# A change to a kernel

A Trainium2 kernel in Tile. Each change is traced through the code before it is run; then its result is given, and at the end why.

## The inputs

From the reference program:

~~~python
D_MODEL = 1024
BATCH = 1
SEQ = 128
DEPTH = 2
DEC_BATCH = 1
DEC_SEQ = 256
PAST_LEN = 128
GRID_W = 64
NA_HEADS = 8
NA_DH = 64
NA_ROWS = 8
NA_COLS = 16
NA_QCOL_BLOCK = 16
NA_KCOL_BLOCK = 32
DIFF_HEADS = 4
DIFF_DH = 64
RET_HEADS = 8
RET_DH = 64
RET_CHUNK = 128
LRU_WIDTH = 512
LRU_BLOCKS = 8
LRU_CONV = 4
LRU_C = 8.0
N_BRANCH = 4
BRANCH_W = 512
D_FF = 4 * D_MODEL
ROPE_BASE = 10000.0
QUERY_BLOCK = 128
EPS = 1e-6
NEG_INF = -1e30
NA_W = NA_HEADS * NA_DH
DIFF_QK_W = 2 * DIFF_HEADS * DIFF_DH
DIFF_V_W = DIFF_HEADS * 2 * DIFF_DH
RET_W = RET_HEADS * RET_DH
IN_WIDTHS = (NA_W, NA_W, NA_W, DIFF_QK_W, DIFF_QK_W, DIFF_V_W, RET_W, RET_W, RET_W, RET_W, LRU_WIDTH, LRU_WIDTH, N_BRANCH * D_MODEL)
IN_WIDTH = sum(IN_WIDTHS)
kernel_name = "hybrid_flow_backbone_ctx_prefix_step"
~~~

The reference program's inputs, by name, type and shape:

~~~text
x_prompt: float32 [1, 128, 1024]
x_sample: float32 [1, 256, 1024]
cache_na_k: float32 [1, 2, 8, 128, 64]
cache_na_v: float32 [1, 2, 8, 128, 64]
cache_diff_k: float32 [1, 2, 2, 4, 128, 64]
cache_diff_v: float32 [1, 2, 4, 128, 128]
state_ret_fwd: float32 [1, 2, 8, 64, 64]
state_ret_bwd: float32 [1, 2, 8, 64, 64]
state_lru_fwd: float32 [1, 2, 512]
state_lru_bwd: float32 [1, 2, 512]
c: float32 [1, 1024]
c_ctx: float32 [1024]
ada_w: float32 [2, 1024, 6144]
ada_b: float32 [2, 6144]
norm_mix_pre: float32 [2, 1024]
norm_mix_post: float32 [2, 1024]
norm_ffn_pre: float32 [2, 1024]
norm_ffn_post: float32 [2, 1024]
w_in: float32 [2, 1024, 10240]
na_rpb: float32 [2, 8, 15, 31]
diff_lq1: float32 [2, 64]
diff_lk1: float32 [2, 64]
diff_lq2: float32 [2, 64]
diff_lk2: float32 [2, 64]
diff_norm: float32 [2, 128]
ret_theta_fwd: float32 [2, 8]
ret_theta_bwd: float32 [2, 8]
ret_norm: float32 [2, 512]
lru_conv_w: float32 [2, 4, 512]
lru_conv_b: float32 [2, 512]
lru_wa_fwd: float32 [2, 8, 64, 64]
lru_ba_fwd: float32 [2, 512]
lru_wx_fwd: float32 [2, 8, 64, 64]
lru_bx_fwd: float32 [2, 512]
lru_lam_fwd: float32 [2, 512]
lru_wa_bwd: float32 [2, 8, 64, 64]
lru_ba_bwd: float32 [2, 512]
lru_wx_bwd: float32 [2, 8, 64, 64]
lru_bx_bwd: float32 [2, 512]
lru_lam_bwd: float32 [2, 512]
w_branch: float32 [2, 4, 512, 1024]
w_out: float32 [2, 1024, 1024]
mlp_w1: float32 [2, 1024, 4096]
mlp_w2: float32 [2, 4096, 1024]
~~~

## The kernel

This version passes the check below. Parts that the changes do not touch are left out, as marked.

~~~python
import math
from contextlib import ExitStack
import numpy as np
import concourse.bass as bass
import concourse.tile as tile
from concourse import mybir
from concourse._compat import with_exitstack
F32 = mybir.dt.float32
F32R = mybir.dt.float32r
AF = mybir.ActivationFunctionType
ALU = mybir.AluOpType
PSUM = bass.MemoryType.PSUM
DRAM = bass.MemoryType.DRAM
# ... lines 14 to 19 left out
C_ID, C_ROT, C_MASK, C_COS, C_SIN, C_REL, C_IO, C_ZF, C_ZB, C_END = (
    0, 128, 256, 320, 576, 832, 1216, 1472, 1473, 1474)
R_MIX, R_FFN, R_CB, R_CW, R_BAF, R_BXF, R_LF, R_BAB, R_BXB, R_LB, R_SF, R_SB, R_RN, R_DN, R_END = (
    0, 8, 16, 20, 36, 40, 44, 48, 52, 56, 60, 64, 68, 72, 73)
def shape_constants():
    t = np.zeros((128, C_END), np.float32)
# ... lines 26 to 33 left out
    kc = np.arange(64)[None, :]
    start = np.clip(qc - 8, 0, 48)
    t[:, C_MASK:C_MASK + 64] = np.where((kc >= start) & (kc < start + 16), 0.0, -1e30)
# ... lines 37 to 50 left out
def hybrid_flow_kernel(ctx: ExitStack, tc: tile.TileContext, I, O):
    nc = tc.nc
    cp = ctx.enter_context(tc.tile_pool(name="cp", bufs=1))
    wp = ctx.enter_context(tc.tile_pool(name="wp", bufs=1))
    sp = ctx.enter_context(tc.tile_pool(name="sp", bufs=1))
# ... lines 56 to 61 left out
    mm = nc.tensor.matmul
    BUFS = {"raw": 2, "wh": 3, "wl": 3}
    def wtile(shape, dt, tag):
        return wp.tile(shape, dt, tag=tag, name=tag, bufs=BUFS[tag])
    def stile(shape, tag, bufs, dt=F32):
        return sp.tile(shape, dt, tag=tag, name=tag, bufs=bufs)
    def ctile(tag):
        return stile([128, 392], tag, 4)
    def tmp():
        return stile([128, 392], "tmp", 9)
    def half():
        return stile([128, 512], "half", 4)
    def big():
        return stile([128, 1024], "big", 4)
    def small(n, tag="small", bufs=24):
        return stile([128, n], tag, bufs)
    def bank(tag="y"):
        return ps.tile([128, 512], F32, tag=tag, name=tag, bufs=6 if tag == "y" else 2)
# ... lines 80 to 86 stand in the diff
    def transpose(out, in_, n=128):
        nc.tensor.transpose(out, in_, ident[0:n, 0:n])
    condT = cp.tile([128, KT, 32], F32, name="condT")
    dve.memset(condT, 0.0)
    pt = bank()
    transpose(pt[:, 0:16], rp[0:16], 16)
    th = small(16)
# ... lines 94 to 97 left out
    mhalf = cp.tile([128, 8], F32, name="mhalf")
# ... lines 99 to 105 left out
    def x_src(l, t):
        if l == 0:
            return I["x_prompt"][0] if t == 0 else I["x_sample"][0, (t - 1) * 128:t * 128]
        return xscr[t * 128:(t + 1) * 128]
    xscr = dp.tile([NTOK, D], F32, name="xscr")
    def load_x(l):
        xs = []
        for t in range(3):
            x = big()
# ... lines 115 to 126 stand in the diff
                                ("lru_lam_bwd", R_LB, 4), ("state_lru_fwd", R_SF, 4), ("state_lru_bwd", R_SB, 4),
                                ("ret_norm", R_RN, 4), ("diff_norm", R_DN, 1)):
                s = I[n]
                s = s[0, l] if n.startswith("state") else s[l]
                if n == "lru_conv_w":
                    s = s.rearrange("i (r c) -> (i r) c", c=128)
# ... lines 133 to 145 stand in the diff
        for d, n in enumerate(("ret_theta_fwd", "ret_theta_bwd")):
            s = I[n]
            nc.scalar.dma_start(thv[:, :, d], bass.AP(tensor=s.tensor, offset=s.offset, ap=[[0, 128], [8, 2], [1, 8]]))
        dl = half().rearrange("p (i l c) -> p i l c", i=4, l=2)
        for i, n in enumerate(("diff_lq1", "diff_lk1", "diff_lq2", "diff_lk2")):
            s = I[n]
            nc.scalar.dma_start(dl[:, i], bass.AP(tensor=s.tensor, offset=s.offset, ap=[[0, 128], [64, 2], [1, 64]]))
# ... lines 153 to 159 left out
        for l in range(DEPTH):
            for d, row in enumerate((R_LF, R_LB)):
                lam = pps[l][:, row:row + 4]
# ... lines 163 to 189 left out
        lp = cp.tile([128, 48], F32, name="lp")
# ... lines 191 to 195 left out
        junk = tmp()[:, 0:64]
        for l in range(DEPTH):
            for c in range(2):
                dve.tensor_mul(junk, dl[:, 2 * c, l], dl[:, 2 * c + 1, l])
                dve.tensor_reduce(e2[:, 2 * l + c:2 * l + c + 1], junk, mybir.AxisListType.X, ALU.add)
        pool.tensor_tensor(e2, ec[:, 0:4], e2, op=ALU.pow)
        yield
        for l in range(DEPTH):
            pp = pps[l]
            li = 0.8 - 0.6 * math.exp(-0.3 * l)
            nlam = cp.tile([128, 1], F32, name=f"nlam{l}")
            dve.tensor_sub(nlam, e2[:, 2 * l + 1:2 * l + 2], e2[:, 2 * l:2 * l + 1])
            dve.tensor_scalar(nlam, nlam, -li, None, op0=ALU.add)
            hb = cp.tile([128, 24], F32, name=f"hb{l}")
            dve.tensor_scalar(hb, pp[:, R_BAF:R_BAF + 24], 0.5, None, op0=ALU.mult)
            dn = cp.tile([128, 1], F32, name=f"dn{l}")
            dve.tensor_scalar(dn, pp[:, R_DN:R_DN + 1], 1.0 - li, None, op0=ALU.mult)
            rn = cp.tile([128, 4], F32, name=f"rn{l}")
            dve.tensor_scalar(rn, pp[:, R_RN:R_RN + 4], 0.5, None, op0=ALU.mult)
            lg = lp[:, 16 * l:16 * l + 16].rearrange("p (d h) -> p d h", d=2)
            lgc = cp.tile([128, 2, 4], F32, name=f"lgc{l}")
            dve.tensor_copy(lgc[0:64], lg[0:64, :, 0::2])
            dve.tensor_copy(lgc[64:128], lg[64:128, :, 1::2])
            nlb = cp.tile([128, 8], F32, name=f"nlb{l}")
            dve.tensor_scalar(nlb, lg[:, 1], -1.0, None, op0=ALU.mult)
            zt = cp.tile([128, 8, 2], F32, name=f"zt{l}")
            for d, col in enumerate((C_ZF, C_ZB)):
                dve.tensor_scalar(zt[:, :, d], lg[:, d], cst[:, col:col + 1], None, op0=ALU.mult)
            act(zt, zt, AF.Exp)
# ... lines 225 to 234 stand in the diff
    LA = 2
    side, active, stream = [], [], []
    def add_load(src, view, pieces):
        ld = dict(src=src, view=view, pieces=[], raw=None, left=len(pieces))
        for sl, dims, fn, pre in pieces:
            ld["pieces"].append(dict(load=ld, sl=sl, dims=dims, fn=fn, pre=pre, op=None, whole=False))
        loads.append(ld)
    def issue_loads(n):
        while state["load"] < min(n, len(loads)):
            i = state["load"]
            if i >= BUFS["raw"] and loads[i - BUFS["raw"]]["left"]:
                break
            ld = loads[i]
            raw = wtile([128, 2048], F32, "raw")
            ld["raw"] = ld["view"](raw)
            nc.sync.dma_start(ld["raw"], ld["src"])
            state["load"] += 1
    def prepare(i):
        while state["split"] <= min(i, len(stream) - 1):
            p = stream[state["split"]]
            ld = p["load"]
            if ld["raw"] is None:
                issue_loads(state["load"] + 1)
# ... lines 258 to 261 left out
            else:
# ... lines 263 to 265 left out
                act(hi, s, AF.Copy)
# ... lines 267 to 270 left out
        issue_loads(len(loads))
    def later(gen, tag, gap=0, wait=2):
        side.append((state["slot"] + wait, gap, gen, tag))
    def step_side():
        while side and state["slot"] >= side[0][0] and state["slot"] - state["last"] >= side[0][1]:
            active.append(side.pop(0)[2:])
# ... lines 277 to 284 left out
    def run_stream():
        stream.extend(p for ld in loads for p in ld["pieces"])
        i = 0
        while i < len(stream):
            p = stream[i]
            prepare(i + LA)
            if p["pre"]:
                p["pre"]()
# ... lines 293 to 301 left out
        return (sp.tile([128, KT, NTOK], F32R, tag="hh", name="hh"), sp.tile([128, KT, NTOK], F32R, tag="hl", name="hl"))
    def halves(v):
        return v[:, 0:512], v[:, 512:1024]
    def sum_squares(parts, in_psum):
        ss = small(2)
        act(half(), parts[0], AF.Square, accum_out=ss[:, 0:1])
        if in_psum:
            act(half(), parts[1], AF.Square, accum_out=ss[:, 1:2])
        else:
            dve.scalar_tensor_tensor(half(), parts[1], 1.0, parts[1], op0=ALU.mult, op1=ALU.mult, accum_out=ss[:, 1:2])
# ... lines 312 to 318 left out
    def post_norm(x, t, y, G):
# ... lines 320 to 325 left out
        d = half()
# ... lines 327 to 329 left out
        d = half()
# ... lines 331 to 333 left out
    def pre_norm(x, t, H, AB, tag):
# ... lines 335 to 339 left out
        hh, hl = H
        xn = [half() for _ in range(2)]
        dve.tensor_scalar(xn[0], x[:, 0:512], r, None, op0=ALU.mult)
        act(xn[1], x[:, 512:1024], AF.Copy, scale=r)
        yield
        ps_ = [bank(tag) for _ in range(2)]
# ... lines 346 to 350 left out
        dst = slice(t * 128, (t + 1) * 128)
        for n in range(2):
            p = ps_[n]
            hf = half()
            for j in range(4):
                k = n * 4 + j
                s = slice(j * 128, (j + 1) * 128)
# ... lines 358 to 362 left out
            act(hh[:, n * 4:n * 4 + 4, dst], hv, AF.Copy)
            dve.tensor_sub(hl[:, n * 4:n * 4 + 4, dst], hv, hh[:, n * 4:n * 4 + 4, dst])
            yield
    def weave(gens, offsets, at, ended):
        alive = set(range(len(gens)))
        s = 0
        while alive:
            if s in at:
                at[s]()
            for g in sorted(alive):
                if s >= offsets[g] and next(gens[g], "end") == "end":
                    alive.remove(g)
                    if ended:
                        ended[g]()
            s += 1
    def until(g, n):
        for _ in range(n):
            next(g)
            yield
# ... lines 382 to 384 left out
    def add_ada(l, g, done, now):
        st = {}
        def start():
            br, pr = half(), half()
            dve.memset(br, 0.0)
            dve.memset(pr, 1.0)
            for q in range(2):
                nc.scalar.dma_start(br[q::32], I["ada_b"][l, g * 2048:(g + 1) * 2048].rearrange("(g c) -> g c", g=4))
                if g:
                    gain = I["norm_mix_post" if g == 1 else "norm_ffn_post"][l].rearrange("(g c) -> g c", g=2)
# ... lines 395 to 397 left out
        def piece(k):
            def fn(raw):
                if k == 0:
                    st["acc"] = bank()
                if k == (0 if now else KT - 3):
                    start()
                for c in range(4):
                    mm(st["acc"][32 * c:32 * c + 32], condT[:, k], raw[:, c * 512:(c + 1) * 512],
                       start=k == 0, stop=k == KT - 1, tile_position=(0, 32 * c))
                if k == KT - 1:
                    R = stile([128, 512], "R", 2) if g else half()
                    dve.tensor_add(R, st["acc"], st["br"])
                    dve.tensor_mul(R, R, st["pr"])
                    def finish():
                        p = bank()
                        for j in range(4):
                            transpose(p[:, j * 128:(j + 1) * 128], R[:, j * 128:(j + 1) * 128])
                        mod = stile([128, 4, 4, 2], "mod", 4)
# ... lines 416 to 420 left out
                    if now:
                        for _ in finish():
                            pass
                    else:
                        later(finish(), "ada")
            return fn
        for k in range(KT):
            src = I["ada_w"][l, k * 128:(k + 1) * 128, g * 2048:(g + 1) * 2048]
            add_load(src, lambda raw: raw, [(None, None, piece(k), None)])
    def scale_cols(mod, c0, pp, row):
        A = stile([128, KT, 2], "A", 2)
        sc = mod[:, c0:c0 + 2].rearrange("p g j q -> p (g j) q")
        for q in range(2):
            dve.scalar_tensor_tensor(A[:, :, q], sc[:, :, q], 1.0, pp[:, row:row + 8], op0=ALU.add, op1=ALU.mult)
        return A
    def gain_tiles(R, r0):
        G = []
        for q in range(2):
            g = []
            for n in range(2):
                t = stile([128, 512], "v", 6)
                s = R[r0 + 32 * n + q:r0 + 32 * n + q + 1, :]
                nc.sync.dma_start(t, bass.AP(tensor=s.tensor, offset=s.offset, ap=[list(s.ap[0]), [0, 128], [1, 512]]))
                g.append(t)
            G.append(g)
        return G
    def triple(p, pairs):
        n = len(pairs)
        for i, (ah, al, bh, bl) in enumerate(pairs):
            mm(p, ah, bh, start=i == 0, stop=False)
            mm(p, ah, bl, start=False, stop=False)
            mm(p, al, bh, start=False, stop=i == n - 1)
    def add_proj_cm(l, c0, n, H, evac, pre=None):
        def piece(i):
            def fn(hi, lo):
                p = bank("mm")[:, 0:NTOK]
# ... lines 457 to 460 left out
        for i in range(0, n, 2):
            src = I["w_in"][l][:, c0 + i * 128:c0 + i * 128 + 256].rearrange("(k p) c -> p k c", p=128)
            add_load(src, lambda raw: raw.rearrange("p (k c) -> p k c", k=KT),
                     [((lambda v, s=s: v[:, :, s * 128:(s + 1) * 128]),
                       (lambda t: t.rearrange("p (k c) -> p k c", k=KT)),
                       piece(i + s), pre if i + s == 0 else None) for s in range(2)])
    def add_proj_tm(l, c0, H, evac, pre=None):
        st = {}
        def part(kq, t, hi, lo):
            hh, hl = H()
            if kq == 0:
                st[t] = bank()
            tk = slice(t * 128, (t + 1) * 128)
            p = st[t]
            for kk in range(2):
                k = kq * 2 + kk
                mm(p, hh[:, k, tk], hi[:, kk], start=k == 0, stop=False)
                mm(p, hl[:, k, tk], hi[:, kk], start=False, stop=False)
                mm(p, hh[:, k, tk], lo[:, kk], start=False, stop=k == KT - 1)
# ... lines 480 to 486 left out
        for khalf in range(2):
            src = I["w_in"][l][khalf * 512:(khalf + 1) * 512, c0:c0 + 512].rearrange("(k p) c -> p k c", p=128)
            add_load(src, lambda raw: raw.rearrange("p (k c) -> p k c", k=4),
                     [((lambda v, s=s: v[:, 2 * s:2 * s + 2]), (lambda t: t.rearrange("p (k c) -> p k c", k=2)),
                       piece(khalf * 2 + s), pre if khalf + s == 0 else None) for s in range(2)])
        return part
    def add_layer(l):
        S = {}
        P = lambda k: LP[l][k]
        def vtile():
            return stile([128, 512], "v", 6)
        def heads(v, n):
            return v.rearrange("p (h d) -> p h d", h=n)
        def v_evac(name, out=None, n=8):
            S[name] = [None] * 3
            def ev(t, p):
                v = vtile()
                act(v, p, AF.Copy)
                S[name][t] = v
                if t == 0 and out is not None:
                    nc.scalar.dma_start(out.rearrange("h t d -> t h d"), heads(v, n))
            return ev
# ... lines 509 to 530 stand in the diff
            for j in range(4):
                transpose(p[:, j * 128:(j + 1) * 128], tiles[j][:, 0:128])
            ko = half()
            act(ko, p, AF.Copy)
            n = 8 // len(outs)
            for i, o in enumerate(outs):
                nc.scalar.dma_start(o, heads(ko[:, i * (512 // len(outs)):(i + 1) * (512 // len(outs))], n))
            yield
        def softmax_stats(sc, W):
            nm = small(1)
            dve.tensor_reduce(nm, sc, mybir.AxisListType.X, ALU.max, negate=True)
            e = tmp()[:, 0:W]
# ... lines 543 to 548 left out
        def rope(x):
            p = bank()[:, 0:256]
            mm(p, rot, x[:, 128:384], start=True, stop=True)
            a = tmp()[:, 0:256]
            pool.tensor_tensor(a, x[:, 128:384], cst[:, C_COS:C_COS + 256], op=ALU.mult)
            b = tmp()[:, 0:256]
            dve.tensor_mul(b, p, cst[:, C_SIN:C_SIN + 256])
            dve.tensor_add(x[:, 128:384], a, b)
        def rope_task(x):
            rope(x)
            yield
        def dq_evac(i, p):
# ... lines 561 to 566 stand in the diff
            act(t[:, 0:NTOK], p, AF.Copy)
            S["dk"][i] = t
# ... lines 569 to 575 stand in the diff
        def diff_head(h):
            pr, rb = h // 2, 64 * (h % 2)
            js = (pr, 2 + pr)
            rs = slice(rb, rb + 64)
            q = [S["dq"][j] for j in js]
            k = [S["dk"][j] for j in js]
            at = big()
            atv = at[:, 0:768].rearrange("p (b t c) -> p b t c", b=3, t=2)
# ... lines 584 to 590 left out
            def sample(t):
                er = []
                for c in range(2):
                    s = bank()[:, 0:384]
                    lq = q[c][rs, 128 + 128 * t:256 + 128 * t]
                    mm(s[:, 0:256], lq, k[c][rs, 128:384], start=True, stop=True)
                    mm(s[:, 256:384], lq, S["dctx"][0][rs, js[c]], start=True, stop=True)
                    er.append(softmax_stats(s, 384))
                return combine(er, 384)
            def put(a, t):
                p = bank()
                for b in range(3):
                    transpose(p[:, b * 128:(b + 1) * 128], a[:, b * 128:(b + 1) * 128])
                act(atv[:, :, t], p[:, 0:384].rearrange("p (b c) -> p b c", b=3), AF.Copy)
# ... lines 605 to 608 left out
            s = bank()
            er = []
            for c in range(2):
                mm(s[:, c * 128:(c + 1) * 128], q[c][rs, 0:128], k[c][rs, 0:128], start=True, stop=True)
            for c in range(2):
                er.append(softmax_stats(s[:, c * 128:(c + 1) * 128], 128))
            ap = combine(er, 128)
# ... lines 616 to 621 stand in the diff
            yield
            o = bank()[:, 0:384]
            hs = slice(h * 128, (h + 1) * 128)
            vs = [S["dv"][1], S["dv"][2], S["dctx"][1]]
            mm(o[:, 0:128], at[:, 768:896], S["dv"][0][:, hs], start=True, stop=True)
            for t in range(2):
                for b in range(3):
                    mm(o[:, 128 + t * 128:256 + t * 128], atv[:, b, t], vs[b][:, hs], start=b == 0, stop=b == 2)
            ss = small(3)
            for r in range(3):
                act(tmp()[:, 0:128], o[:, r * 128:(r + 1) * 128], AF.Square, accum_out=ss[:, r:r + 1])
            rr = rstd_(ss, 3, 128)
# ... lines 634 to 639 stand in the diff
                transpose(p[:, r * 128:(r + 1) * 128], on[:, r * 128:(r + 1) * 128])
            y = q[h % 2][:, 0:384]
            act(y, p, AF.Copy, scale=P("dn"))
            S["yB"][h] = y
            yield
        S["yB"] = [None] * 4
        S["yfree"] = True
        S["xd"], S["gg"], S["yD"] = [None] * 4, [None] * 4, [None] * 4
        NL = 386
        def lx_evac(j, p):
            xp = tmp()
# ... lines 651 to 653 left out
            act(xp[:, 1:129], p[:, 0:128], AF.Copy)
            act(xp[:, 131:387], p[:, 128:384], AF.Copy)
            xd = ctile("setB_x")
            cw = lambda i: P("pp")[:, R_CW + 4 * i + j:R_CW + 4 * i + j + 1]
            dve.tensor_scalar(xd[:, 0:NL], xp[:, 0:NL], cw(0), P("pp")[:, R_CB + j:R_CB + j + 1], op0=ALU.mult, op1=ALU.add)
            for i in range(1, 4):
                dve.scalar_tensor_tensor(xd[:, 0:NL], xp[:, i:NL + i], cw(i), xd[:, 0:NL], op0=ALU.mult, op1=ALU.add)
            S["xd"][j] = xd
        def lg_evac(j, p):
            g = ctile("setB_g")
            gv = g[:, 0:NTOK]
            act(gv, p, AF.Copy)
            a = tmp()[:, 0:NTOK]
            act(a, p, AF.Square)
            dve.tensor_scalar(a, a, 0.044715, 1.0, op0=ALU.mult, op1=ALU.add)
            pool.tensor_tensor(a, a, gv, op=ALU.mult)
            act(a, a, AF.Tanh, scale=GELU_C)
            dve.scalar_tensor_tensor(gv, a, 1.0, gv, op0=ALU.add, op1=ALU.mult)
            S["gg"][j] = g
# ... lines 673 to 688 stand in the diff
            for d in range(2):
                base = 12 * d
# ... lines 691 to 697 stand in the diff
                kl = P("kl")[:, d, j:j + 1]
                L, u = ths
                dve.tensor_scalar(L, L, kl, kl, op0=ALU.mult, op1=ALU.add)
                dve.scalar_tensor_tensor(u, u, 1.0, xd, op0=ALU.add, op1=ALU.mult)
                a = tmp()[:, 0:NL]
                act(a, L, AF.Exp)
                act(L, L, AF.Tanh)
                sq = tmp()[:, 0:NL]
                pool.tensor_tensor(sq, a, a, op=ALU.mult)
                dve.scalar_tensor_tensor(L, sq, 1.0, L, op0=ALU.add, op1=ALU.mult)
                A.append(a)
                U.append(u)
                Sq.append(L)
# ... lines 711 to 714 left out
            for d in range(2):
# ... lines 716 to 718 left out
                st = P("pp")[:, (R_SF, R_SB)[d] + j:(R_SF, R_SB)[d] + j + 1]
                for s, init in ((slice(0, 128), 0.0), (slice(130, 386), st)):
# ... lines 721 to 724 left out
                hs.append(h)
            pool.tensor_copy(hst[:, j:j + 1], hs[0][:, 127:128])
            pool.tensor_copy(hst[:, 4 + j:5 + j], hs[1][:, 0:1])
            gg = S["gg"][j]
            for s, o in ((slice(0, 128), slice(0, 128)), (slice(130, 386), slice(128, 384))):
                pool.tensor_tensor(hs[0][:, s], hs[0][:, s], hs[1][:, s], op=ALU.add)
                dve.scalar_tensor_tensor(gg[:, o], hs[0][:, s], 0.5, gg[:, o], op0=ALU.mult, op1=ALU.mult)
# ... lines 732 to 737 stand in the diff
                act(ho, p[0:8, 0:128], AF.Copy)
                nc.scalar.dma_start(O["lru_f"][0, l].rearrange("(r c) -> r c", c=128), ho[0:4])
                nc.scalar.dma_start(O["lru_b"][0, l].rearrange("(r c) -> r c", c=128), ho[4:8])
                yield
        S["rq"], S["rk"], S["sg"], S["yC"] = [None] * 4, [None] * 4, [None] * 4, [None] * 4
        def rg_evac(j, p):
            g = ctile("setA_g")
            gv = g[:, 0:NTOK]
            a = tmp()[:, 0:NTOK]
# ... lines 747 to 753 stand in the diff
        def rk_evac(j, p):
# ... lines 755 to 765 stand in the diff
        def ret_pair(j):
            q, k = S["rq"][j], S["rk"][j]
            v = S["rv"]
            Dm = []
            for hh in range(2):
                h = 2 * j + hh
                a = tmp()[:, 0:384]
                rel = cst[:, C_REL:C_REL + 384]
# ... lines 774 to 776 left out
                Dm.append(a)
            qx = []
            io = cst[:, C_IO:C_IO + 256]
            for d in range(2):
                e = tmp()[:, 0:256]
                act(e, io if d == 0 else io[:, ::-1], AF.Exp, scale=P("lgc")[:, d, j:j + 1])
                pool.tensor_tensor(e, e, q[:, 128:384], op=ALU.mult)
                qx.append(e)
            yield
            inn = []
            for hh in range(2):
                r = slice(64 * hh, 64 * hh + 64)
                b = big()
                p = bank()
                for m in range(2):
                    mm(p[:, m * 256:(m + 1) * 256], k[r, 128 + 128 * m:256 + 128 * m], q[r, 128:384], start=True, stop=True)
                dve.tensor_mul(b[:, 0:256], p[:, 0:256], Dm[hh][:, 128:384])
                dve.tensor_mul(b[:, 256:512], p[:, 256:512], Dm[hh][:, 0:256])
                inn.append(b)
            yield
            for hh in range(2):
                r = slice(64 * hh, 64 * hh + 64)
                p = bank()[:, 0:128]
                mm(p, k[r, 0:128], q[r, 0:128], start=True, stop=True)
                dve.tensor_mul(inn[hh][:, 512:640], p, Dm[hh][:, 128:256])
            p = bank()[:, 0:128]
            transpose(p, k[:, 0:128])
            kz = tmp()[:, 0:256].rearrange("p (h d c) -> p h d c", h=2, d=2)
# ... lines 805 to 810 stand in the diff
                hs = slice((2 * j + hh) * 64, (2 * j + hh) * 64 + 64)
                mm(o[:, hh * 64:hh * 64 + 64], inn[hh][:, 512:640], v[0][:, hs], start=True, stop=True)
            for t in range(2):
                oc = slice(128 + t * 128, 256 + t * 128)
                for d in range(2):
                    mm(o[:, oc], qx[d][:, t * 128:(t + 1) * 128], sbd[:, d, j], start=d == 0, stop=False)
                for hh in range(2):
                    hs = slice((2 * j + hh) * 64, (2 * j + hh) * 64 + 64)
                    for m in range(2):
                        mm(o[:, 128 + t * 128 + hh * 64:192 + t * 128 + hh * 64],
                           inn[hh][:, m * 256 + t * 128:m * 256 + t * 128 + 128], v[1 + m][:, hs],
                           start=False, stop=m == 1 and hh == 1)
            for hh in range(2):
                hs = slice((2 * j + hh) * 64, (2 * j + hh) * 64 + 64)
                mm(o[:, 384 + hh * 64:448 + hh * 64], kz[:, hh].rearrange("p d c -> p (d c)"), v[0][:, hs], start=True, stop=True)
            so = tmp()[:, 0:128]
            act(so, o[:, 384:512], AF.Copy)
            sq = tmp()[:, 0:384]
            act(sq, o[:, 0:384], AF.Square)
            ss = small(6)
            dve.tensor_reduce(ss, sq.rearrange("p (r c) -> p r c", r=6), mybir.AxisListType.X, ALU.add)
            rr = rstd_(ss, 6, 64)
            on = tmp()[:, 0:384]
            dve.tensor_tensor(on.rearrange("p (r c) -> p r c", r=6), o[:, 0:384].rearrange("p (r c) -> p r c", r=6),
                              rr[:, :, None].to_broadcast([128, 6, 64]), op=ALU.mult)
# ... lines 836 to 841 stand in the diff
            y = q[:, 0:384]
            dve.scalar_tensor_tensor(y, p, P("rn")[:, j:j + 1], S["sg"][j], op0=ALU.mult, op1=ALU.mult)
            S["yC"][j] = y
            yield
        S["nq"], S["nk"], S["yA"] = [None] * 4, [None] * 4, [None] * 4
        def backward(t):
            return t[:, 128:384].rearrange("p (r c) -> p r c", r=4)[:, :, ::-1]
        def nq_evac(i, p):
            t = ctile("setB_x")
# ... lines 851 to 862 stand in the diff
                later(S["split_yA"](), "yA")
# ... lines 864 to 878 stand in the diff
            def sample(t):
                es = []
                for hh in range(2):
                    r = slice(64 * hh, 64 * hh + 64)
                    s = bank()[:, 0:384]
                    lq = q[r, 128 + 128 * t:256 + 128 * t]
                    loc, cx = (slice(0, 256), slice(256, 384)) if t == 0 else (slice(128, 384), slice(0, 128))
                    mm(s[:, loc], lq, k[r, 128:384], start=True, stop=True)
# ... lines 887 to 893 stand in the diff
                    rr = small(1)
                    dve.reciprocal(rr, sm)
                    dve.tensor_scalar(z, z, rr, None, op0=ALU.mult)
                    es.append(z)
                return es
            def put(es, t):
                order = (0, 1, 2) if t == 0 else (2, 0, 1)
                for hh in range(2):
                    p = bank()
                    for c in range(3):
                        transpose(p[:, order[c] * 128:(order[c] + 1) * 128], es[hh][:, c * 128:(c + 1) * 128])
                    act(ptv[hh][:, :, t], p[:, 0:384].rearrange("p (b c) -> p b c", b=3), AF.Copy)
# ... lines 906 to 911 stand in the diff
            ep = []
            for hh in range(2):
                r = slice(64 * hh, 64 * hh + 64)
                s = bank()[:, 0:128]
                mm(s, q[r, 0:128], k[r, 0:128], start=True, stop=True)
                e, rr = softmax_stats(s, 128)
                dve.tensor_scalar(e, e, rr, None, op0=ALU.mult)
                ep.append(e)
# ... lines 920 to 925 stand in the diff
            for hh in range(2):
                act(pts[hh][:, 768:896], p[:, hh * 128:(hh + 1) * 128], AF.Copy)
            yield
            o = bank()[:, 0:384]
            vs = [S["nv"][1], S["nv"][2], vc]
            hsl = [slice((2 * j + hh) * 64, (2 * j + hh) * 64 + 64) for hh in range(2)]
            for hh in range(2):
                mm(o[64 * hh:64 * hh + 64, 0:128], S["nv"][0][:, hsl[hh]], pts[hh][:, 768:896],
                   start=True, stop=True, tile_position=(0, 64 * hh))
            for b in range(3):
                for hh in range(2):
                    mm(o[64 * hh:64 * hh + 64, 128:384], vs[b][:, hsl[hh]], ptv[hh][:, b].rearrange("p t c -> p (t c)"),
                       start=b == 0, stop=b == 2, tile_position=(0, 64 * hh))
            y = q[:, 0:384]
            act(y[:, 0:128], o[:, 0:128], AF.Copy)
            act(backward(q), o[:, 128:384].rearrange("p (r c) -> p r c", r=4), AF.Copy)
            S["yA"][j] = y
            yield
        acc, th = {}, {}
        def gate_evac(i, p):
            t = stile([128, NTOK], "th", 4)
            act(t, p, AF.Tanh, scale=0.5)
            th[i] = t
        def split_m(d):
            mh, ml = S["M"]
            act(mh[:, d], acc[d], AF.Copy, scale=0.5)
            dve.scalar_tensor_tensor(ml[:, d], acc[d], 0.5, mh[:, d], op0=ALU.mult, op1=ALU.subtract)
        def add_gate_branch(bi, ykey, first, last):
            Y = {}
            def split_y(j):
                yh, yl = stile([128, NTOK], "yh", 4, F32R), stile([128, NTOK], "yl", 4, F32R)
                act(yh, S[ykey][j], AF.Copy)
                dve.tensor_sub(yl, S[ykey][j], yh)
                Y["h"].append(yh)
                Y["l"].append(yl)
# ... lines 961 to 971 left out
            def piece(dd):
                def fn(hi, lo):
                    for s in range(2):
                        d = 2 * dd + s
                        p = bank("mm")[:, 0:NTOK]
                        c = slice(s * 128, (s + 1) * 128)
                        triple(p, [(hi[:, k, c], lo[:, k, c], Y["h"][k], Y["l"][k]) for k in range(4)])
                        if first:
                            acc[d] = stile([128, NTOK], "acc", 8)
# ... lines 981 to 993 left out
            for dq in range(2):
                add_proj_cm(l, 6144 + bi * 1024 + dq * 512, 4, H, lambda i, p, dq=dq: gate_evac(dq * 4 + i, p))
                src = I["w_branch"][l, bi][:, dq * 512:(dq + 1) * 512].rearrange("(k p) c -> p k c", p=128)
# ... lines 997 to 1001 left out
        def out_mm(k, t, hi, lo):
            mh, ml = S["M"]
            tk = slice(t * 128, (t + 1) * 128)
            for n in range(2):
                p, c = S["y"][t][n], slice(n * 512, (n + 1) * 512)
                mm(p, mh[:, k, tk], hi[:, c], start=k == 0, stop=False)
                mm(p, ml[:, k, tk], hi[:, c], start=False, stop=False)
                mm(p, mh[:, k, tk], lo[:, c], start=False, stop=k == KT - 1)
        def add_out():
            def piece(k):
                def fn(hi, lo):
                    if k == 0:
                        S["y"] = [[bank() for _ in range(2)] for _ in range(3)]
# ... lines 1015 to 1017 left out
            def first():
                S["X"] = load_x(l)
                S["G"] = gain_tiles(G[(l, 1)][0], 0)
                S["A2"] = scale_cols(G[(l, 2)][1], 0, pps[l], R_FFN)
                S["B2"] = G[(l, 1)][1][:, 2:4].rearrange("p g j q -> p (g j) q")
            for k in range(0, KT, 2):
                src = I["w_out"][l][k * 128:(k + 2) * 128].rearrange("(k p) c -> p k c", p=128)
# ... lines 1025 to 1027 left out
            tail = loads[-1]["pieces"][0]
            tail["whole"], tail["fn"] = True, out_tail
        def out_tail(i):
# ... lines 1031 to 1035 left out
            up_p = [bank("mm") for _ in range(2)]
# ... lines 1037 to 1039 left out
            gens = [chain(post_norm(S["X"][t], t, S["y"][t], S["G"]),
                          pre_norm(S["X"][t], t, S["H2"], (S["A2"], S["B2"]), "y")) for t in range(3)]
            weave(gens, (0, 3, 6), {6: lambda: prepare(i + 3)},
                  {0: lambda: ups(slice(0, 128)), 1: lambda: None, 2: lambda: ups(slice(128, 384))})
# ... lines 1044 to 1046 left out
            S["z"] = [[bank() for _ in range(2)] for _ in range(3)]
# ... lines 1048 to 1052 left out
        def up_evac(f, p):
            p = p[:, 0:NTOK]
            r = tmp()[:, 0:NTOK]
            act(r, p, AF.Relu)
            dve.tensor_mul(r, r, p)
            sh = stile([128, NTOK], "yh", 4, F32R)
            sl = stile([128, NTOK], "yl", 4, F32R)
            act(sh, r, AF.Copy)
            dve.tensor_sub(sl, r, sh)
            s_[f] = (sh, sl)
        def down_mm(f, t, hi, lo):
            sh, sl = s_[f]
            tk = slice(t * 128, (t + 1) * 128)
            for n in range(2):
                p, c = S["z"][t][n], slice(n * 512, (n + 1) * 512)
                mm(p, sh[:, tk], hi[:, c], start=f == 0, stop=False)
                mm(p, sl[:, tk], hi[:, c], start=False, stop=False)
                mm(p, sh[:, tk], lo[:, c], start=False, stop=f == 31)
        def add_mlp():
            def up(f):
                def fn(hi, lo):
                    p = bank("mm")
                    up_mm(p, slice(0, NTOK), hi, lo)
# ... lines 1076 to 1082 left out
            for f in range(0, 32, 2):
                src = I["mlp_w1"][l][:, f * 128:f * 128 + 256].rearrange("(k p) c -> p k c", p=128)
# ... lines 1085 to 1087 left out
                src = I["mlp_w2"][l][f * 128:f * 128 + 256].rearrange("(k p) c -> p k c", p=128)
                add_load(src, lambda raw: raw.rearrange("p (k c) -> p k c", k=2),
                         [((lambda v, s=s: v[:, s]), (lambda t: t), down(f + s), None) for s in range(2)])
            tail = loads[-1]["pieces"][0]
            tail["whole"], tail["fn"] = True, mlp_tail
        def mlp_tail(i):
# ... lines 1094 to 1098 left out
            if nxt is None:
                def out(t):
                    dst = O["y_p"][0] if t == 0 else O["y_s"][0, (t - 1) * 128:t * 128]
                    nc.sync.dma_start(dst, S["X"][t])
                weave([post_norm(S["X"][t], t, S["z"][t], S["G2"]) for t in range(3)], (0, 3, 6), {},
                      {t: (lambda t=t: out(t)) for t in range(3)})
                return 2
            H = nxt["S"]["H"] = hl_tiles()
            nxt["S"]["hst"] = stile([128, 8], "hst", 2)
            A, B = mix_cols(l + 1)
            def save(t):
                nc.scalar.dma_start(xscr[t * 128:(t + 1) * 128], S["X"][t])
# ... lines 1111 to 1114 left out
            gens = [chain(post_norm(S["X"][t], t, S["z"][t], S["G2"]),
                          pre_norm(S["X"][t], t, H, (A, B), "mm"), save(t)) for t in range(3)]
            weave(gens, (0, 3, 6), {6: lambda: prepare(i + 4)}, {t: (lambda t=t: first(t)) for t in range(3)})
# ... lines 1118 to 1128 left out
        add_gate_branch(1, "yB", True, False)
# ... lines 1130 to 1133 left out
        add_proj_cm(l, col(0), 4, H, nq_evac)
        add_proj_cm(l, col(1), 4, H, nk_evac)
        add_gate_branch(2, "yC", False, False)
        add_gate_branch(0, "yA", False, True)
        add_out()
        n_mixer = len(loads)
        add_mlp()
# ... lines 1141 to 1147 stand in the diff
        return scale_cols(mod, 2, pps[l], R_MIX), mod[:, 0:2].rearrange("p g j q -> p (g j) q")
    def ada(l, g, now=False):
        def done(R, mod):
            G[(l, g)] = (R, mod)
        add_ada(l, g, done, now)
    def take(f, *a):
        n = len(loads)
        r = f(*a)
        out = loads[n:]
        del loads[n:]
        return r, out
    ada(0, 0, True)
    start_at = len(loads)
    for l in range(DEPTH):
        ad = []
        for ll, g in ((l, 1), (l, 2), (l + 1, 0)):
            if ll < DEPTH:
                ad += take(ada, ll, g)[1]
        lay, body = take(add_layer, l)
        lay["n_mixer"] -= len(loads)
        layers.append(lay)
        for i, ld in enumerate(body):
            loads.append(ld)
# ... lines 1171 to 1183 stand in the diff
                layers[0]["first"](kq, t, *stream[i + kq]["op"])
        weave(early, (0, 2, 4), {}, {t: (lambda t=t: first(t)) for t in range(3)})
        later(stage_params(), "par", 0, 0)
        return 3
    p0 = loads[start_at]["pieces"][0]
    p0["whole"], p0["fn"] = True, start
    run_stream()
_INS = ['x_prompt', 'x_sample', 'cache_na_k', 'cache_na_v', 'cache_diff_k', 'cache_diff_v', 'state_ret_fwd',
        'state_ret_bwd', 'state_lru_fwd', 'state_lru_bwd', 'c', 'c_ctx', 'ada_w', 'ada_b', 'norm_mix_pre',
# ... lines 1193 to 1201 left out
def kernel(**inputs):
# ... lines 1203 to 1206 left out
    for name in _INS + ["const"]:
        a = shape_constants() if name == "const" else np.ascontiguousarray(inputs[name])
# ... lines 1209 to 1215 left out
    return tuple(np.asarray(r.results[0][f"out_{name}"]) for name, _ in _OUTS)
~~~

## The check

Each version is built for the chip and then run in the instruction-level simulator with its race detector on. The run must end, and the outputs must be finite and agree with the reference within bounds. A version can fail by a data race, a semaphore race, a deadlock, NaN or inf, wrong values, a read of memory that it has not written, or a refusal by the build. The simulator fills memory that was never written with NaN and refuses most reads of bytes that still belong to an earlier tile. Tile gives a tile its slot at its first write; tiles of one tag take their slots in the order in which the code first writes them, while other ready work may be reordered; a deadlock over slots is found when the kernel is built.

## Change 1, to the kernel above

~~~diff
--- before.py
+++ after.py
@@ -80,7 +80,7 @@
     cst = cp.tile([128, C_END], F32, name="cst")
     ident = cst[:, C_ID:C_ID + 128]
     rot = cst[:, C_ROT:C_ROT + 128]
-    rp = stile([16, 128], "rows", 2)
+    rp = half()[0:16, 0:128]
     nc.sync.dma_start(rp[0:8], I["c_ctx"].rearrange("(r c) -> r c", c=128))
     nc.sync.dma_start(rp[8:16], I["c"].rearrange("o (r c) -> (o r) c", c=128))
     nc.sync.dma_start(cst[:, 0:128], I["const"][:, 0:128])
@@ -115,12 +115,10 @@
             nc.sync.dma_start(x, x_src(l, t))
             xs.append(x)
         return xs
-    X = load_x(0)
-    nc.scalar.dma_start(cst[:, 128:C_END], I["const"][:, 128:C_END])
     def stage_rows():
         pps = []
         for l in range(DEPTH):
-            r = stile([R_END, 128], "rows", 2)
+            r = half()[0:R_END, 0:128]
             for n, row, cnt in (("norm_mix_pre", R_MIX, 8), ("norm_ffn_pre", R_FFN, 8), ("lru_conv_b", R_CB, 4),
                                 ("lru_conv_w", R_CW, 16), ("lru_ba_fwd", R_BAF, 4), ("lru_bx_fwd", R_BXF, 4),
                                 ("lru_lam_fwd", R_LF, 4), ("lru_ba_bwd", R_BAB, 4), ("lru_bx_bwd", R_BXB, 4),
@@ -133,13 +131,14 @@
                 else:
                     s = s.rearrange("(r c) -> r c", c=128)
                 nc.scalar.dma_start(r[row:row + cnt], s)
-            p = bank()
-            transpose(p[:, 0:R_END], r, R_END)
-            pp = cp.tile([128, R_END], F32, name=f"pp{l}")
-            act(pp, p[:, 0:R_END], AF.Copy)
-            pps.append(pp)
+            pps.append((r, cp.tile([128, R_END], F32, name=f"pp{l}")))
         return pps
+    def turn_rows(r, pp):
+        p = bank()
+        transpose(p[:, 0:R_END], r, R_END)
+        act(pp, p[:, 0:R_END], AF.Copy)
     def stage_params():
+        turn_rows(*rows[1])
         scr = tmp()
         thb = scr[:, 0:48]
         thv = thb[:, 0:32].rearrange("p (l d h) -> p l d h", l=2, d=2)
@@ -225,10 +224,10 @@
             LP[l].update(nlam=nlam, hb=hb, dn=dn, rn=rn, lg=lg, nlb=nlb, lgc=lgc, zt=zt,
                          kl=lp[:, 32 + 8 * l:40 + 8 * l].rearrange("p (d j) -> p d j", d=2))
             yield
-    lw = [cp.tile([128, 4, 128], F32, name=f"lw{i}") for i in range(2)]
     sbd = cp.tile([128, 2, 4, 128], F32, name="sbd")
-    bia = [cp.tile([128, 640], F32, name=f"bia{i}") for i in range(2)]
-    for z in (*lw, sbd, *bia):
+    bia = [cp.tile([128, 640], F32, name=f"bia{i}") for i in range(4)]
+    pool.memset(sbd, 0.0)
+    for z in bia:
         pool.memset(z, 0.0)
     loads = []
     state = dict(load=0, split=0, slot=0, last=-100)
@@ -509,22 +508,25 @@
         def load_ctx(kname, vname, comps):
             kr = half()
             if comps:
-                nc.sync.dma_start(kr.rearrange("p (c h d) -> p c h d", c=2, h=4)[:, 0], I[kname][0, l, 0].rearrange("h t d -> t h d"))
-                nc.sync.dma_start(kr.rearrange("p (c h d) -> p c h d", c=2, h=4)[:, 1], I[kname][0, l, 1].rearrange("h t d -> t h d"))
+                nc.scalar.dma_start(kr.rearrange("p (c h d) -> p c h d", c=2, h=4)[:, 0], I[kname][0, l, 0].rearrange("h t d -> t h d"))
+                nc.scalar.dma_start(kr.rearrange("p (c h d) -> p c h d", c=2, h=4)[:, 1], I[kname][0, l, 1].rearrange("h t d -> t h d"))
                 vh = 4
             else:
-                nc.sync.dma_start(heads(kr, 8), I[kname][0, l].rearrange("h t d -> t h d"))
+                nc.scalar.dma_start(heads(kr, 8), I[kname][0, l].rearrange("h t d -> t h d"))
                 vh = 8
             vc = stile([128, 512], "vctx", 1)
-            nc.sync.dma_start(heads(vc, vh), I[vname][0, l].rearrange("h t d -> t h d"))
+            nc.scalar.dma_start(heads(vc, vh), I[vname][0, l].rearrange("h t d -> t h d"))
+            return kr, vc
+        def ctx_task(key, kname, vname, comps):
+            kr, vc = load_ctx(kname, vname, comps)
+            for _ in range(4):
+                yield
             p = bank()
             for j in range(4):
                 transpose(p[:, j * 128:(j + 1) * 128], kr[:, j * 128:(j + 1) * 128])
             kc = stile([128, 4, 128], "kctx", 1)
             act(kc, p.rearrange("p (j c) -> p j c", j=4), AF.Copy)
-            return kc, vc
-        def ctx_task(key, kname, vname, comps):
-            S[key] = load_ctx(kname, vname, comps)
+            S[key] = kc, vc
             yield
         def key_out(tiles, outs):
             p = bank()
@@ -561,6 +563,9 @@
             t = ctile("setA_q")
             act(t[:, 0:NTOK], p, AF.Copy, scale=0.125)
             S["dq"][i] = t
+            if i == 0:
+                lru_load()
+                later(ctx_task("dctx", "cache_diff_k", "cache_diff_v", True), "yB", 0, 0)
             later(rope_task(t), "yB")
         def dk_evac(i, p):
             t = ctile("setA_k")
@@ -569,7 +574,6 @@
             later(rope_task(t), "yB")
             if i == 3:
                 later(key_out(S["dk"], [O["df_k"][0, l, c].rearrange("h t d -> t h d") for c in range(2)]), "yB")
-                later(ctx_task("dctx", "cache_diff_k", "cache_diff_v", True), "yB")
                 for h in range(4):
                     later(diff_head(h), "yB", 2 if h else 1)
                 later(S["split_yB"](), "yB")
@@ -616,6 +620,7 @@
             put(a0, 0)
             yield
             put(a1, 1)
+            yield
             p = bank()
             transpose(p[:, 0:128], ap)
             act(at[:, 768:896], p[:, 0:128], AF.Copy)
@@ -634,6 +639,7 @@
             on = tmp()[:, 0:384]
             dve.tensor_tensor(on.rearrange("p (r c) -> p r c", r=3), o.rearrange("p (r c) -> p r c", r=3),
                               rr[:, :, None].to_broadcast([128, 3, 128]), op=ALU.mult)
+            yield
             yield
             p = bank()[:, 0:384]
             for r in range(3):
@@ -673,16 +679,12 @@
             later(lru_tile(j), "yD", 2)
             if j == 3:
                 later(S["split_yD"](), "yD")
-        def lru_load(j):
-            w = lw[j % 2]
+        def lru_w(m):
+            return bia[m][:, 128:384].rearrange("p (j e) -> p j e", j=4)
+        def lru_load():
             for m, n in enumerate(("lru_wa_fwd", "lru_wx_fwd", "lru_wa_bwd", "lru_wx_bwd")):
-                for hh in range(2):
-                    r = slice(64 * hh, 64 * hh + 64)
-                    nc.sync.dma_start(w[r, m, r], I[n][l, 2 * j + hh])
+                nc.scalar.dma_start(lru_w(m), I[n][l].rearrange("(j q) d e -> (q d) j e", q=2))
         def lru_tile(j):
-            lru_load(j)
-            yield
-            w = lw[j % 2]
             xd = S["xd"][j][:, 0:NL]
             hst = S["hst"]
             A, U, Sq = [], [], []
@@ -691,7 +693,9 @@
                 ths = []
                 for m in range(2):
                     p = bank()[:, 0:NL]
-                    mm(p, w[:, 2 * d + m], xd, start=True, stop=True)
+                    w = lru_w(2 * d + m)
+                    for r in (slice(0, 64), slice(64, 128)):
+                        mm(p[r], w[r, j], xd[r], start=True, stop=True, tile_position=(r.start, r.start))
                     th = tmp()[:, 0:NL]
                     act(th, p, AF.Tanh, scale=0.5, bias=P("hb")[:, base + 4 * m + j:base + 4 * m + j + 1])
                     ths.append(th)
@@ -732,6 +736,7 @@
             S["yD"][j] = gg[:, 0:NTOK]
             yield
             if j == 3:
+                yield
                 p = bank()
                 transpose(p[0:8, 0:128], hst)
                 ho = stile([8, 128], "ho", 1)
@@ -747,7 +752,14 @@
             act(a, p, AF.Tanh, scale=0.5)
             dve.scalar_tensor_tensor(gv, a, 1.0, p, op0=ALU.add, op1=ALU.mult)
             S["sg"][j] = gv
+            if j == 0:
+                for d, n in enumerate(("state_ret_fwd", "state_ret_bwd")):
+                    for hh in range(2):
+                        r = slice(64 * hh, 64 * hh + 64)
+                        nc.scalar.dma_start(sbd[r, d, :, r], I[n][0, l, hh::2].rearrange("j d e -> d j e"))
         def rq_evac(j, p):
+            if j == 0:
+                later(ctx_task("nctx", "cache_na_k", "cache_na_v", False), "yA", 0, 0)
             t = ctile("setA_q")
             act(t[:, 0:NTOK], p, AF.Copy)
             S["rq"][j] = t
@@ -755,11 +767,6 @@
             t = ctile("setA_k")
             act(t[:, 0:NTOK], p, AF.Copy, scale=0.125)
             S["rk"][j] = t
-            if j == 0:
-                for d, n in enumerate(("state_ret_fwd", "state_ret_bwd")):
-                    for hh in range(2):
-                        r = slice(64 * hh, 64 * hh + 64)
-                        nc.sync.dma_start(sbd[r, d, :, r], I[n][0, l, hh::2].rearrange("j d e -> d j e"))
             later(ret_pair(j), "yC", 2)
             if j == 3:
                 later(S["split_yC"](), "yC")
@@ -805,6 +812,7 @@
             for hh in range(2):
                 for d in range(2):
                     dve.tensor_scalar(kz[:, hh, d], p[:, hh * 64:hh * 64 + 64], P("zt")[:, 2 * j + hh, d:d + 1], None, op0=ALU.mult)
+            yield
             yield
             o = bank()
             for hh in range(2):
@@ -836,6 +844,7 @@
             nc.scalar.dma_start(O["ret_f"][0, l, 2 * j:2 * j + 2].rearrange("h d e -> d h e"), heads(so[0:64], 2))
             nc.scalar.dma_start(O["ret_b"][0, l, 2 * j:2 * j + 2].rearrange("h d e -> d h e"), heads(so[64:128], 2))
             yield
+            yield
             p = bank()[:, 0:384]
             for r in range(3):
                 transpose(p[:, r * 128:(r + 1) * 128], on[:, r * 128:(r + 1) * 128])
@@ -851,12 +860,13 @@
             act(t[:, 0:128], p[:, 0:128], AF.Copy, scale=0.125)
             act(backward(t), p[:, 128:384].rearrange("p (r c) -> p r c", r=4), AF.Copy, scale=0.125)
             S["nq"][i] = t
+            if i == 0:
+                na_bias(0)
+                na_bias(1)
         def nk_evac(i, p):
             t = ctile("setB_g")
             act(t[:, 0:NTOK], p, AF.Copy)
             S["nk"][i] = t
-            if i == 0:
-                later(ctx_task("nctx", "cache_na_k", "cache_na_v", False), "yA")
             later(na_pair(i), "yA", 3 if i else 1)
             if i == 3:
                 later(key_out(S["nk"], [O["na_k"][0, l].rearrange("h t d -> t h d")]), "yA")
@@ -864,15 +874,16 @@
         def na_bias(j):
             rpb = I["na_rpb"]
             for hh in range(2):
-                b = bia[hh][:, 128:512]
+                b = bia[2 * (j % 2) + hh][:, 128:512]
                 for par in range(2):
                     off = rpb.offset + ((l * 8 + 2 * j + hh) * 15 + 5 - par) * 31 - 48
-                    nc.sync.dma_start(b[64 * par:64 * par + 64].rearrange("p (j c) -> p j c", j=6),
-                                      bass.AP(tensor=rpb.tensor, offset=off, ap=[[1, 64], [31, 6], [1, 64]]))
-                bv = b.rearrange("p (j c) -> p j c", j=6)
+                    nc.scalar.dma_start(b[64 * par:64 * par + 64].rearrange("p (j c) -> p j c", j=6),
+                                        bass.AP(tensor=rpb.tensor, offset=off, ap=[[1, 64], [31, 6], [1, 64]]))
+        def na_pair(j):
+            bj = bia[2 * (j % 2):2 * (j % 2) + 2]
+            for hh in range(2):
+                bv = bj[hh][:, 128:512].rearrange("p (j c) -> p j c", j=6)
                 pool.tensor_tensor(bv, bv, cst[:, None, C_MASK:C_MASK + 64].to_broadcast([128, 6, 64]), op=ALU.add)
-        def na_pair(j):
-            na_bias(j)
             q, k = S["nq"][j], S["nk"][j]
             kc, vc = S["nctx"]
             yield
@@ -887,7 +898,7 @@
                     mm(s[:, cx], lq, kc[r, j], start=True, stop=True)
                     z = tmp()[:, 0:384]
                     nm = small(1)
-                    bb = bia[hh][:, 256:640] if t == 0 else bia[hh][:, 0:384]
+                    bb = bj[hh][:, 256:640] if t == 0 else bj[hh][:, 0:384]
                     dve.tensor_tensor_reduce(z, s, bb, -1.0, 3e38, ALU.add, ALU.min, nm)
                     sm = small(1)
                     act(z, z, AF.Exp, scale=-1.0, bias=nm, accum_out=sm)
@@ -906,6 +917,8 @@
             e0 = sample(0)
             yield
             e1 = sample(1)
+            if j < 2:
+                na_bias(j + 2)
             pts = [big() for _ in range(2)]
             ptv = [b[:, 0:768].rearrange("p (b t c) -> p b t c", b=3, t=2) for b in pts]
             yield
@@ -920,6 +933,7 @@
             put(e0, 0)
             yield
             put(e1, 1)
+            yield
             p = bank()
             for hh in range(2):
                 transpose(p[:, hh * 128:(hh + 1) * 128], ep[hh])
@@ -1141,7 +1155,8 @@
         return dict(S=S, first=first, n_mixer=n_mixer)
     G = {}
     layers = []
-    pps = stage_rows()
+    rows = stage_rows()
+    pps = [pp for _, pp in rows]
     LP = [dict(pp=pp) for pp in pps]
     def mix_cols(l):
         mod = G[(l, 0)][1]
@@ -1171,13 +1186,19 @@
             if 4 <= i < lay["n_mixer"] - 6 and ad:
                 loads.append(ad.pop(0))
         assert not ad
+    issue_loads(2)
+    X = load_x(0)
+    nc.sync.dma_start(cst[:, 128:C_END], I["const"][:, 128:C_END])
     S0 = layers[0]["S"]
     S0["H"] = hl_tiles()
     S0["hst"] = stile([128, 8], "hst", 2)
     AB = []
     early = [pre_norm(X[t], t, S0["H"], AB, "mm" if t == 2 else "y") for t in range(3)]
-    weave([until(g, 4) for g in early], (0, 1, 2), {}, None)
+    def early_norm():
+        weave([until(g, 4) for g in early], (0, 1, 2), {}, None)
+    loads[4]["pieces"][0]["pre"] = early_norm
     def start(i):
+        turn_rows(*rows[0])
         AB.extend(mix_cols(0))
         def first(t):
             for kq in range(3):
~~~

### Trace

1. The diff, in order.
   - `rp` moves from tag `rows` to `half` (4 slots of [128,512]).
   - `load_x(0)` and the load of the rest of `cst` move to the end of setup.
   - `stage_rows` puts both row tiles in `half`. Their transposes move into `turn_rows`, which takes a `bank()` of tag `y`. `rows[1]` is turned in `stage_params` and `rows[0]` in `start(i)`.
   - `lw` is removed and `bia` grows from 2 to 4 tiles. LRU weights live in `bia[m][:, 128:384]`.
   - `load_ctx` DMAs go to the scalar queue, and `ctx_task` yields 4 times before its transposes.
   - `dq_evac(0)` issues `lru_load` and the `dctx` task.
   - Extra yields appear in `diff_head`, `lru_tile`, `ret_pair` and `na_pair`.
   - The LRU matmul becomes two 64x64 tiles.
   - The `sbd` load moves to `rg_evac`, and `nctx` is queued at `rq_evac(0)`.
   - `na_bias` alternates between pairs of `bia`. The mask add is in `na_pair`.
   - `issue_loads(2)` comes before `load_x(0)`. `early_norm` becomes the `pre` of `loads[4]`.

2. Question: is the block-diagonal LRU product preserved without `lw`? `"(j q) d e -> (q d) j e", q=2` puts head 2j+q at partitions 64q to 64q+63, free index j. For j=0 the two tiles contract partitions 0:64 with head 0 and 64:128 with head 1. For j=3 they take heads 6 and 7. The outputs are `p[0:64]` and `p[64:128]`, at tile positions (0,0) and (64,64). All 128 output partitions are written and `start=True` is set on both. The two tiles touch different quadrants (0-1 and 2-3), so neither clears the other's bits. The Trainium skill's PSUM page names a same bank × quadrant as the danger for row tiles, and these quadrants are disjoint. This closes.

3. Question: do the `bia` margins stay zero? `lru_w` writes columns 128:384 and `na_bias` writes 128:512 over all six blocks on both partition halves. Columns 0:128 and 512:640 keep the memset's zero. The read windows `256:640` and `0:384` cover only these and the columns that `na_bias` writes. Values agree.

4. Question: does `na_bias(j + 2)` overwrite biases still in use? For j=0 it writes `bia[0]`, `bia[1]` after `sample(1)` of pair 0 was traced, so its last read precedes the write. Pair 1 uses `bia[2]`, `bia[3]`. For j=1 it writes 2 and 3; for j=2,3 nothing is issued. Tile tracks the write-after-read. Whether every `lru_tile` is traced before `nq_evac(0)` depends on lines 1118 to 1133, partly left out. The verdict does not need them.

5. Question: what does `half` hold as the stream begins? First writes run in code order: `rp`, `rows[0]`, `rows[1]`. `rp` is read by `transpose(pt[:, 0:16], rp[0:16], 16)` at once, so its slot comes back. `rows[0]` has its only reader in `turn_rows(*rows[0])` inside `start(i)`, and `rows[1]` in `stage_params`, queued later still. So two slots of four stay taken.

6. Next come the loads. `ada(0, 0, True)` fills `loads[0]` to `loads[7]`, one piece each, and later loads are appended after them (`start_at`). At piece k=0, `if k == (0 if now else KT - 3)` is true, so `start()` runs: `br, pr = half(), half()` and two memsets. The live `half` tiles are now `rows[0]`, `rows[1]`, `br`, `pr`: 4 of 4. `br` and `pr` are read last at k=7 by `dve.tensor_add(R, st["acc"], st["br"])` and `dve.tensor_mul(R, R, st["pr"])`. Lines 395 to 397 are left out, but these reads name the entries.

7. At i=4 the stream calls `p["pre"]()`, which is `early_norm`, before the k=4 matmuls. It runs `until(g, 4)` over three `pre_norm` generators. Each writes `xn = [half() for _ in range(2)]` before a printed yield. If the unseen stats lines use `sum_squares`, a scratch half comes even before them. Either way the next first write of tag `half` needs a fifth slot.

8. Question: can one of the four be released without that write?
   - `br` and `pr`: their release needs the write of `R`. For g=0, `R = stile(...) if g else half()` gives a `half`, first written after the `xn` tiles by tag order. The write of `R` therefore waits for the blocked `xn`.
   - `rows[0]`: its transpose depends only on its DMAs and `ident`, so it might be hoisted. It writes `p = bank()`, tag `y`. Before that in code, `finish()` for `now` runs inline at k=7 and takes `p = bank()`, also `y`, first written by transposes of `R`. Same-tag first writes keep code order, so the bank of `turn_rows` waits for the bank of `finish`, which waits for `R`, which waits for `xn`.
   - `rows[1]`: its transpose comes later in `stage_params`, also into a `y` bank, behind the same chain.

   All four exits lead back to the blocked write, so the cycle closes.

9. Question: did the old arrangement avoid this? There the row tiles had tag `rows` and were transposed at once. `weave([until(g, 4)...])` ran before `run_stream`, so `br` and `pr` were not live. `half` then had no long holder during the early norms. The count of 4 slots is consistent with that version passing.

10. Question: could `early_norm` run before `start()` of k=0? `run_stream` walks i upward, calling `fn` of 0 to 3 before `pre` of 4. `prepare` only splits and issues loads. The order stands.

11. Remaining places. The extra yields only shift side work. The `sbd` load in `rg_evac` touches only the diagonal blocks, and the off-diagonal zeros remain. `cst` past column 128 is loaded before the stream is traced, so its readers, in `stage_params` and later, follow the load. Nothing here comes before the slot cycle.

12. Forecast. The unseen order of the LRU and neighbourhood branches is only a possible concern. The `half` exhaustion at `loads[4]` is certain on every schedule: `rows[0]`, `rows[1]`, `br` and `pr` hold all four slots, and each release sits behind `xn`. The build should find a deadlock over slots.

Verdict before the run: it deadlocks (chance of passing: 4 in 100).

### Result

The version deadlocked.

~~~text
DeadlockException: Deadlock detected!
Tile half_175 (needed by I-176, InstActivation from kernel.py::306) is waiting for a slot of tag 'half' (without tag= or offset=, a tile's tag is its name) of pool 'sp' (bufs=4); all of that tag's slots are held by half_113, half_144, half_145, half_97.
Tile raw_250 (needed by I-251, InstDMACopy from kernel.py::249) is waiting for a slot of tag 'raw' (without tag= or offset=, a tile's tag is its name) of pool 'wp' (bufs=2); all of that tag's slots are held by raw_166, raw_172.
If the tiles on a line above must be live at the same time, raise bufs= for their tag or give some of them another tag.
  line 1234, in kernel: with tile.TileContext(nc) as tc:
~~~

## Trying a fix

Steps 5 to 8 of the trace found this: `half_175` is the early norms' fifth `half`; `half_97`, `half_113`, `half_144` and `half_145` match `rows[0]`, `rows[1]`, `br` and `pr`. `raw_250` belongs to the second line, the load queue stalled behind them. Both row tiles must be turned before the norms write.

~~~diff
--- before.py
+++ after.py
@@ -139,5 +139,4 @@
         act(pp, p[:, 0:R_END], AF.Copy)
     def stage_params():
-        turn_rows(*rows[1])
         scr = tmp()
         thb = scr[:, 0:48]
@@ -1196,8 +1195,9 @@
     early = [pre_norm(X[t], t, S0["H"], AB, "mm" if t == 2 else "y") for t in range(3)]
     def early_norm():
+        for r, pp in rows:
+            turn_rows(r, pp)
         weave([until(g, 4) for g in early], (0, 1, 2), {}, None)
     loads[4]["pieces"][0]["pre"] = early_norm
     def start(i):
-        turn_rows(*rows[0])
         AB.extend(mix_cols(0))
         def first(t):
~~~

With both turns traced first in `early_norm`, their `y` banks precede those of `finish`, so both row slots come back without `R`. Two `half` slots remain beside `br` and `pr`, enough for one pair `xn`, which its transposes then free. Banks of tag `y` peak likely at five before `finish`, which fits six. SBUF is unchanged. Left-out norm lines, `kr` held over four yields, or a value fault behind the deadlock could still fail it. Chance of passing: 73 in 100.

The patched version passed the check.

The run confirms that turning both row tiles at the head of `early_norm` ends the slot deadlock; it passed the check but was not run on a chip. The patch cures the fault for the check. The try calls `half_175` "the early norms' fifth `half`", but it is the first `half` that the norms write, and the fifth that the tag would have to hold at once. The patch gives up part of the deferral: the row transposes now precede the k=4 matmuls. "Both row tiles must be turned before the norms write" is too strong, since another tag with slots to spare would also serve. That `xn` is freed by its transposes, and the bank count of five, rest on left-out lines.

## Why change 1 failed

The deciding rule, that tiles of one tag are first written in code order, comes from the stated check. In the original kernel, `rows` had its own tag and its tiles were transposed at once, and the norms ran before `run_stream`. The patched version keeps the row tiles in `half`, but places their last readers ahead of the norms' first writes.

On a chip. The build stops while the instructions are being ordered, so no program exists and nothing reaches a chip.

The trace in hindsight. The forecast was right, and for the right cause; steps 5 to 8 decided it. Step 7 left open whether a `sum_squares` scratch or `xn` comes first, since lines are left out; the message names an activation, which fits the `Square` scratch. Step 6 relied on left-out lines for which `half` tiles fill `st["br"]` and `st["pr"]`. Step 4 left the order of LRU work and `nq_evac(0)` open; the deadlock says nothing of that, but the patched version passed with those lines unchanged. The trace did not foresee the `raw` line. Step 2 closed its question too soon: it gives the danger for row tiles as one bank × quadrant, which is what was measured, but the same page also quotes the vendor that different row tiles cannot access one PSUM bank at the same time, and the two LRU tiles are row tiles of one bank. Neither run settles that point.

To carry over. When a scratch tile moves into a shared tag while its last reader is deferred, or a stage that needs the tag moves between another holder's first write and last read, count the tiles live at that stage. Then check whether each release, including the slots its own outputs need, comes behind the blocked write.
